# A change to a kernel

A Trainium2 kernel in Tile. Each change is traced through the code before it is run; then its result is given, and at the end why.

## The inputs

From the reference program:

~~~python
D_MODEL = 1024
BATCH = 1
SEQ = 512
DEPTH = 2
N_MIXERS = 2
N_HGRN_LAYERS = (DEPTH + 1) // 2
N_DSA_LAYERS = DEPTH // 2
HGRN_EXPAND = 128
HGRN_HEADS = D_MODEL // HGRN_EXPAND
HGRN_DK = HGRN_EXPAND
HGRN_DV = D_MODEL // HGRN_HEADS
HGRN_CHUNK = 32
ATT_HEADS = 16
ATT_HEAD_DIM = D_MODEL // ATT_HEADS
ATT_KV_HEADS = 2
ATT_GROUP = ATT_HEADS // ATT_KV_HEADS
IDX_HEADS = 8
IDX_HEAD_DIM = 64
TOPK_MAX = 256
Q_BLOCK = 128
DSA_SPLITS = (ATT_HEADS * ATT_HEAD_DIM, ATT_KV_HEADS * ATT_HEAD_DIM, ATT_KV_HEADS * ATT_HEAD_DIM,
              IDX_HEADS * IDX_HEAD_DIM, IDX_HEAD_DIM, IDX_HEADS)
DSA_IN_WIDTH = sum(DSA_SPLITS)
REL_BUCKETS = 32
REL_MAX_DIST = 128
D_FF = 2816
CONV_WIDTH = 3
EPS = 1e-6
NEG_BIG = -1e30
TINY = 1e-30
kernel_name = "hybrid_hgrn2_dsa_convffn_trunk"
_drawn_inputs = setup_inputs
def setup_inputs(seed: int = 0) -> dict:
    key = jax.random.key(seed)
    ks = jax.random.split(key, 16)
    D = D_MODEL
    def dense(k, shape, fan_in):
        return jax.random.normal(k, shape, jnp.float32) * fan_in ** -0.5
    return {
        "x": jax.random.normal(ks[0], (BATCH, SEQ, D), jnp.float32),
        "attn_norm": 1.0 + 0.05 * jax.random.normal(ks[1], (DEPTH, D), jnp.float32),
        "ffn_norm": 1.0 + 0.05 * jax.random.normal(ks[2], (DEPTH, D), jnp.float32),
        "hgrn_w_in": dense(ks[3], (N_HGRN_LAYERS, D, 4 * D), D),
        "hgrn_w_out": dense(ks[4], (N_HGRN_LAYERS, D, D), D),
        "hgrn_gate_norm": 1.0 + 0.05 * jax.random.normal(ks[5], (N_HGRN_LAYERS, HGRN_DV), jnp.float32),
        "hgrn_lower_bounds": 0.1 * jax.random.normal(ks[6], (N_HGRN_LAYERS, D), jnp.float32),
        "dsa_w_in": dense(ks[7], (N_DSA_LAYERS, D, DSA_IN_WIDTH), D),
        "dsa_w_out": dense(ks[8], (N_DSA_LAYERS, D, D), D),
        "rel_bias": 0.1 * jax.random.normal(ks[9], (REL_BUCKETS, ATT_HEADS), jnp.float32),
        "ffn_w_up": dense(ks[10], (DEPTH, D, 2 * D_FF), D),
        "ffn_conv_w": dense(ks[11], (DEPTH, CONV_WIDTH, 2 * D_FF), CONV_WIDTH),
        "ffn_conv_b": 0.01 * jax.random.normal(ks[12], (DEPTH, 2 * D_FF), jnp.float32),
        "ffn_w_down": dense(ks[13], (DEPTH, D_FF, D), D_FF),
        "final_norm": 1.0 + 0.05 * jax.random.normal(ks[14], (D,), jnp.float32),
    }
def setup_inputs(seed=0):
    import zlib
    import numpy as np
    out = dict(_drawn_inputs(seed))
    spreads = {}
    factors = {'rel_bias': 5.201, 'ffn_conv_b': 4.448}
    for name, (base, spread) in spreads.items():
        noise = np.random.default_rng([zlib.crc32(name.encode()), seed]).standard_normal(out[name].shape)
        drawn = base * np.exp(spread * noise) if base else spread * noise
        out[name] = __import__('jax').numpy.asarray(drawn.astype(out[name].dtype))
    for name, factor in factors.items():
        out[name] = (out[name] * factor).astype(out[name].dtype)
    return out
~~~

## The kernel

This version passes the check below. Parts that the changes do not touch are left out, as marked.

~~~python
from contextlib import ExitStack
import concourse.bass as bass
import concourse.tile as tile
from concourse import mybir
from concourse._compat import with_exitstack
from concourse.masks import make_identity
F32 = mybir.dt.float32
F32R = mybir.dt.float32r
BF16 = mybir.dt.bfloat16
U8 = mybir.dt.uint8
AF = mybir.ActivationFunctionType
ALU = mybir.AluOpType
PSUM = bass.MemoryType.PSUM
DRAM = bass.MemoryType.DRAM
P = 128
D = 1024
T = 512
KB = D // P
TT = T // P
EPS = 1e-6
NEG = -1e30
TINY = 1e-30
DFF = 2816
FB = DFF // P
NH = 8
AH = 16
BAND = 384
LEVELS = (4, 8, 16)
REL_BUCKETS = 32
REL_MAX = 128
START, RATE, LEV = 3.8, 0.55, 1.25
@with_exitstack
def trunk(ctx: ExitStack, tc: tile.TileContext, xT, vecs, convs, hgrn_w_in, hgrn_w_out, dsa_w_in, dsa_w_out,
          rel_bias, ffn_w_up, ffn_w_down, c_masks, c_onehot, out, dbg=None, stop=99):
    nc = tc.nc
    dbg = dbg or {}
    ctx.enter_context(tc.manual_schedule(engines={mybir.EngineType.PE}))
    const = ctx.enter_context(tc.tile_pool(name="const", bufs=1))
    wraw = ctx.enter_context(tc.tile_pool(name="wraw", bufs=3))
    wsp = ctx.enter_context(tc.tile_pool(name="wsp", bufs=3))
    ps = ctx.enter_context(tc.tile_pool(name="ps", bufs=8, space=PSUM))
    dram = ctx.enter_context(tc.tile_pool(name="dram", bufs=1, space=DRAM))
    def bank(name):
        return ps.tile([P, 512], F32, name=name, tag="bank")
    def show(key, ap):
        if key in dbg:
            nc.sync.dma_start(dbg[key], ap)
    xp = ctx.enter_context(tc.tile_pool(name="xp", bufs=1))
    hT = xp.tile([P, KB, T], F32, name="hT")
    xh = xp.tile([P, KB, T], F32R, name="xh")
    xl = xp.tile([P, KB, T], F32R, name="xl")
    nrm = ctx.enter_context(tc.tile_pool(name="nrm", bufs=2))
    cols = const.tile([P, 49], F32, name="cols")
    nc.scalar.dma_start(cols, vecs)
    gn_col = cols[:, 48:49]
    ident = const.tile([P, P], F32, name="ident")
    make_identity(nc, ident)
    convc = const.tile([P, 2, 4, 2 * FB], F32, name="convc")
    ones = const.tile([P, 2], F32, name="ones")
    nc.vector.memset(ones, 1.0)
    warm = const.tile([P, 2], F32, name="warm")
    nc.scalar.activation(warm, ones, AF.Exp)
    half = const.tile([P, 4], F32, name="half")
    nc.gpsimd.memset(half, -0.5)
    ones_r = const.tile([P, P], F32R, name="ones_r")
    nc.vector.memset(ones_r.bitcast(F32), 1.0)
    wb = bank("wb")
    for _ in range(8):
        nc.tensor.matmul(wb, ones_r, ones_r[:, None, :].to_broadcast([P, 4, P]), start=True, stop=True)
    rstd_c = const.tile([P, TT], F32, name="rstd_c")
    rstd_r = const.tile([P, T], F32, name="rstd_r")
    far = const.tile([P, AH], F32, name="far")
    sqa = const.tile([P, T], F32, name="sqa")
    Z = dram.tile([AH, P, BAND], F32, name="Z")
    def gain(base, k):
        return cols[:, base + k:base + k + 1]
    def late_constants():
        yield 6.0
        raw = wraw.tile([P, 1024], F32, name="wr", tag="wr")
# ... lines 80 to 82 left out
        for i in range(3):
            nc.vector.tensor_copy(pairs[:, i], mk[:, None, i * 64:i * 64 + 64].to_broadcast([P, TT, 64]))
        nc.scalar.dma_start(convc.rearrange("p l w b -> p (l w b)"), convs)
        nc.scalar.dma_start(far, bass.AP(tensor=rel_bias.tensor, offset=rel_bias.offset + (REL_BUCKETS - 1) * AH,
                                         ap=[[0, P], [1, AH]]))
        rb, oneh = raw[:REL_BUCKETS, 1000:1000 + AH], raw[:REL_BUCKETS, 576:576 + BAND]
        nc.scalar.dma_start(rb, rel_bias)
        nc.scalar.dma_start(oneh, c_onehot)
        yield 6.0
        pz = bank("pz")
        nc.tensor.matmul(pz[:AH, :BAND], rb, oneh, start=True, stop=True)
        bz = mk[:AH, :BAND]
        nc.vector.tensor_copy(bz[:, :256], pz[:AH, :256])
        nc.vector.memset(bz[:, 256:], NEG)
        nc.scalar.dma_start(Z, bz[:, None, :].to_broadcast([AH, P, BAND]))
    def split_gain(base, k):
        nc.scalar.activation(xh[:, k, :], hT[:, k, :], AF.Copy, scale=gain(base, k))
        nc.vector.scalar_tensor_tensor(xl[:, k, :], hT[:, k, :], gain(base, k), xh[:, k, :].bitcast(F32),
                                       op0=ALU.mult, op1=ALU.subtract)
    lo_engine = [nc.vector]
    def split(dst_h, dst_l, src, lo=nc.vector, hi=None):
        if hi:
            hi.tensor_copy(dst_h, src)
        else:
            nc.scalar.activation(dst_h, src, AF.Copy)
        lo.tensor_tensor(dst_l, src, dst_h.bitcast(F32), op=ALU.subtract)
    def wunit(src, nk, n, first=False, dst=None):
        raw = wraw.tile([P, 1024], F32, name="wr", tag="wr")
        rv = raw[:, :nk * n].rearrange("p (k n) -> p k n", k=nk)
        nc.sync.dma_start(rv, src.rearrange("(k p) n -> p k n", p=P))
        if dst:
            hi, lo = (a.rearrange("p a b -> p (a b)") for a in dst)
        else:
            hi = wsp.tile([P, 1024], F32R, name="whi", tag="whi")
            lo = wsp.tile([P, 1024], F32R, name="wlo", tag="wlo")
        split(hi[:, :nk * n], lo[:, :nk * n], raw[:, :nk * n], lo_engine[0], nc.vector if first else None)
        return (hi[:, :nk * n].rearrange("p (k n) -> p k n", k=nk),
                lo[:, :nk * n].rearrange("p (k n) -> p k n", k=nk))
    def mm3(o, ah, al, bh, bl, start, stop):
        nc.tensor.matmul(o, ah, bh, start=start, stop=False)
        nc.tensor.matmul(o, ah, bl, start=False, stop=False)
        nc.tensor.matmul(o, al, bh, start=False, stop=stop)
    def proj_T(w, c0, n=P, hook=None):
        wh, wl = wunit(w[:, c0:c0 + n], KB, n)
        o = bank("pj")
        for k in range(KB):
            mm3(o[:n], wh[:, k, :], wl[:, k, :], xh[:, k, :], xl[:, k, :], k == 0, k == KB - 1)
            yield 0.65
            if hook and k in hook:
                hook[k]()
        return o
    side, done = [], set()
    def add_side(gen, rate=1.0):
        side.append([gen, rate, 0.0])
    def step(e):
        c = next(e[0], None)
        if c is None:
            side.remove(e)
        else:
            e[2] -= c
    def weave(gen):
        for c in gen:
            for e in list(side):
                e[2] += c * e[1]
                while e in side and e[2] > 0:
                    step(e)
    def drain(until=lambda: False):
        while side and not until():
            step(side[0])
            side.append(side.pop(0)) if side else None
    def square(n, pool=None):
        if n == 0:
            nc.scalar.activation(sqa, hT[:, n, :], AF.Square)
        else:
            sq = pool.tile([P, T], F32, name="sq", tag="tmp", bufs=3) if pool else nrm.tile([P, T], F32, name="sq", bufs=1)
            nc.scalar.activation(sq, hT[:, n, :], AF.Square)
            (nc.gpsimd if pool else nc.vector).tensor_tensor(sqa, sqa, sq, op=ALU.add)
    def after_block(base, n):
        if base is not None:
            split_gain(base, n)
        square(n)
        if base is None:
            add_side(turn_out(n))
    def turn_out(n):
        nc.scalar.activation(hT[:, n, :], hT[:, n, :], AF.Copy, scale=gain(40, n))
        yield 4.0 + 1.2 * (n % 4)
        pt = bank("pt")
        for t in range(TT):
            nc.tensor.transpose(pt[:, t * P:(t + 1) * P], hT[:, n, t * P:(t + 1) * P], ident)
        nc.scalar.activation(hT[:, n, :], pt, AF.Copy)
        yield 0.5
    def norm_chain(wait=3.6):
# ... lines 175 to 178 left out
        dg = nrm.tile([P, T], F32, name="sq", bufs=1).rearrange("p (a b) -> p a b", b=P)
        ms = nrm.tile([P, TT], F32, name="ms")
# ... lines 181 to 192 left out
    def rows():
        assert f"rows{len(norms)}" in done
        return rstd_r
    def out_proj(w, nk, bh, bl, base, need=None, pre=(), groups=((0, 4), (4, 2), (6, 1), (7, 1))):
        pre = list(pre)
        for n0, nn in groups:
            acc = [bank("px") for _ in range(nn)]
            step_k = 8 // nn
            for k0 in range(0, nk, step_k):
                kn = min(step_k, nk - k0)
                wh, wl = pre.pop(0) if pre else wunit(w[k0 * P:(k0 + kn) * P, n0 * P:(n0 + nn) * P], kn, nn * P)
                for kk in range(kn):
                    k = k0 + kk
                    if need:
                        need(k)
                    for n in range(nn):
                        mm3(acc[n], wh[:, kk, n * P:(n + 1) * P], wl[:, kk, n * P:(n + 1) * P],
                            bh[:, k, :], bl[:, k, :], k == 0, k == nk - 1)
                        yield 0.65
            for n in range(nn):
                nc.vector.tensor_tensor(hT[:, n0 + n, :], acc[n], hT[:, n0 + n, :], op=ALU.add)
                after_block(base, n0 + n)
    def last_blocks(w, nk, bh, bl):
        parts = []
        for hf in range(2):
# ... lines 218 to 234 left out
    def leave(hf, n, acc, cs):
        h, s2 = hT[:, 6 + n, cs], nrm.tile([P, T], F32, name="sq", bufs=1)[:, :256]
# ... lines 237 to 244 left out
        pt, pq = leaving[hf], leaving["pq", hf]
# ... lines 246 to 254 left out
        ms = nrm.tile([P, TT], F32, name="ms")
# ... lines 256 to 265 left out
    def ffn(l, next_base):
        with tc.tile_pool(name=f"ff{l}", bufs=1) as fp, tc.tile_pool(name=f"fw{l}", bufs=2) as fw:
            ah = fp.tile([P, FB, T], F32R, name="ah")
            al = fp.tile([P, FB, T], F32R, name="al")
            ub = [fp.tile([P, T + 2], F32, name=f"ub{i}") for i in range(4)]
            for u in ub:
                nc.gpsimd.memset(u[:, 0:2], 0.0)
            def conv(o, b, i):
                u = ub[i]
                nc.vector.tensor_tensor(u[:, 2:], o, rows(), op=ALU.mult)
                c = fw.tile([P, T], F32, name="c", bufs=4)
                cc = [convc[:, l, w, b:b + 1] for w in range(4)]
                nc.scalar.activation(c, u[:, 2:], AF.Identity, scale=cc[2], bias=cc[3])
                nc.vector.scalar_tensor_tensor(c, u[:, 1:T + 1], cc[1], c, op0=ALU.mult, op1=ALU.add)
                nc.vector.scalar_tensor_tensor(c, u[:, 0:T], cc[0], c, op0=ALU.mult, op1=ALU.add)
                return c
            def finish(j, pg, pu):
                g = conv(pg, j, (2 * j) % 4)
                nc.scalar.activation(g, g, AF.Silu)
                u = conv(pu, FB + j, (2 * j + 1) % 4)
                nc.vector.tensor_tensor(g, g, u, op=ALU.mult)
                split(ah[:, j, :], al[:, j, :], g)
            def up():
                pend = None
                for j in range(FB):
                    pg = yield from proj_T(ffn_w_up[l], j * P)
                    if pend:
                        finish(*pend)
                    pu = yield from proj_T(ffn_w_up[l], DFF + j * P)
                    pend = (j, pg, pu)
                yield 0
                finish(*pend)
# ... lines 298 to 307 left out
    hg = sh.enter_context(tc.tile_pool(name="hg", bufs=1))
    hw = sh.enter_context(tc.tile_pool(name="hw", bufs=2))
    masks = hg.tile([P, len(LEVELS), P], U8, name="masks")
    pairs = hg.tile([P, 3, TT, 64], U8, name="pairs")
    vN = hg.tile([P, TT, D], F32, name="vN")
    oh = hg.tile([P, NH, T], F32R, name="oh")
    ol = hg.tile([P, NH, T], F32R, name="ol")
    lb_e = hg.tile([P, NH], F32, name="lb_e")
    lb = hg.tile([P, NH], F32, name="lb")
    omlb = hg.tile([P, NH], F32, name="omlb")
    lbr = hg.tile([P, NH], F32, name="lbr")
    bl = cols[:, 32:40]
    def lower_bound():
        nc.vector.tensor_tensor(lb_e, bl, bl, op=ALU.subtract)
        nc.scalar.activation(lb_e, lb_e, AF.Exp)
        nc.vector.reciprocal(lbr, lb_e)
        nc.vector.tensor_tensor(lb_e, lb_e, lbr, op=ALU.mult)
        nc.vector.tensor_tensor(lb, lb_e, lb_e, op=ALU.subtract)
        nc.vector.tensor_scalar(omlb, lb, -1.0, 1.0, op0=ALU.mult, op1=ALU.add)
# ... lines 327 to 362 left out
    def values_out():
        for t in range(TT):
            nc.scalar.activation(vN[:, t, :512], vacc[t], AF.Copy, scale=rstd_c[:, t:t + 1])
    heads = {}
    def fq(h):
        hs = slice(h, h + 1)
        pf = yield from proj_T(w_in, D + h * P)
        f = hw.tile([P, T], F32, name="f", bufs=3)
        k = hw.tile([P, T], F32, name="k", bufs=3)
        def forget():
            fr = hw.tile([P, T], F32, name="fr", tag="tmp", bufs=3)
            nc.vector.tensor_tensor(fr, pf, rows(), op=ALU.mult)
            nc.scalar.activation(f, fr, AF.Sigmoid)
            nc.scalar.activation(k, fr, AF.Sigmoid, scale=-1.0)
            nc.vector.tensor_scalar(f, f, omlb[:, hs], lb[:, hs], op0=ALU.mult, op1=ALU.add)
            nc.vector.tensor_scalar(f, f, TINY, None, op0=ALU.max)
            nc.vector.tensor_scalar(k, k, omlb[:, hs], None, op0=ALU.mult)
            if h == 0:
                values_out()
        pq = yield from proj_T(w_in, h * P, hook={3: forget})
        q = hw.tile([P, T], F32, name="q", bufs=3)
        nc.vector.tensor_tensor(q, pq, rows(), op=ALU.mult)
        heads[h] = [q, f, k]
    def gate(h):
        pg = yield from proj_T(w_in, 3 * D + h * P)
        g = hw.tile([P, T], F32, name="g")
        nc.vector.tensor_tensor(g, pg, rows(), op=ALU.mult)
        gs = hw.tile([P, T], F32, name="gs", tag="tmp", bufs=3)
        nc.scalar.activation(gs, g, AF.Sigmoid)
        nc.gpsimd.tensor_tensor(g, g, gs, op=ALU.mult)
        heads[h].append(g)
    def recur(h):
        q, f, k = heads[h]
        Sd = hw.tile([P, TT, P], F32, name="Sd")
        S1 = hw.tile([P, 2, P], F32, name="S1")
        S2 = hw.tile([P, 2, 256], F32, name="S2")
        qf = hw.tile([P, T], F32, name="qf")
        nc.vector.tensor_tensor(qf, q, f, op=ALU.mult)
        w = [hw.tile([P, T], F32, name=f"w{i}", tag="tmp", bufs=3) for i in range(3)]
        q2, k2, f2 = (a.rearrange("p (n two) -> p n two", two=2) for a in (qf, k, f))
        q4, k4 = (a.rearrange("p (n four) -> p n four", four=4) for a in (qf, k))
        ftree = hw.tile([P, T], F32, name="ftree")
# ... lines 405 to 429 left out
        wp = []
        for i, n in enumerate((512, 512, 256)):
            wh = hw.tile([P, n], F32R, name=f"wh{i}", bufs=1)
            wl = hw.tile([P, n], F32R, name=f"wl{i}", bufs=1)
# ... lines 434 to 452 left out
        while m < T:
# ... lines 454 to 474 left out
            if m in (16, 32):
                kc = hw.tile([P, 256], F32, name="kc")
# ... lines 477 to 505 left out
        sq = hw.tile([P, P], F32, name="sqo")
        so = hw.tile([P, TT], F32, name="so")
# ... lines 508 to 510 left out
        ro = hw.tile([P, TT], F32, name="ro")
        nc.gpsimd.tensor_tensor(ro, so, half, op=ALU.pow)
        y = hw.tile([P, TT, P], F32, name="y")
# ... lines 514 to 518 left out
        pt = bank("pt")
# ... lines 520 to 523 left out
        nc.vector.scalar_tensor_tensor(g, pt, gn_col, g, op0=ALU.mult, op1=ALU.mult)
# ... lines 525 to 539 left out
    def need(k):
        drain(lambda: k in done)
    weave(out_proj(hgrn_w_out[0], KB, oh, ol, 16, need))
    assert not side
    show("oh", oh.bitcast(F32))
    sh.close()
    show("h1", hT)
    if stop <= 1:
        return
    ffn(0, 8)
    show("h2", hT)
    if stop <= 2:
        return
    w_in = dsa_w_in[0]
    O_K, O_V, O_QI = D, D + P, D + 2 * P
    O_KI = O_QI + 512
    with ExitStack() as sx:
        ds_ = sx.enter_context(tc.tile_pool(name="ds", bufs=1))
        bias = ds_.tile([P, AH, T], F32, name="bias")
        qh = ds_.tile([P, KB, T], F32R, name="qh")
        ql = ds_.tile([P, KB, T], F32R, name="ql")
        kh = [ds_.tile([P, T], F32R, name=f"kh{i}") for i in range(2)]
        kl = [ds_.tile([P, T], F32R, name=f"kl{i}") for i in range(2)]
        rows2 = (slice(0, 64), slice(64, 128))
        def stack(b, src, lo):
            a, c = qh[:, b, :], ql[:, b, :]
            top_, bot = rows2
            nc.scalar.activation(a[top_], src[top_], AF.Copy)
            nc.scalar.activation(c[bot], src[bot], AF.Copy)
            lo.tensor_tensor(a[bot], src[top_], a[top_].bitcast(F32), op=ALU.subtract)
            lo.tensor_tensor(c[top_], src[bot], c[bot].bitcast(F32), op=ALU.subtract)
        vh = ds_.tile([P, 3, 2, 192], F32R, name="vh")
        vl = ds_.tile([P, 3, 2, 192], F32R, name="vl")
        vf = ds_.tile([P, 3, 2, 192], F32, name="vf")
        sel = [None] + [ds_.tile([P, (t + 1) * P], BF16, name=f"sel{t}") for t in range(1, TT)]
        identb = ds_.tile([P, P], BF16, name="identb")
        wN = ds_.tile([P, TT, 8], F32, name="wN")
        scs = ds_.tile([P, 9 * P], F32, name="scs")
        sc = [None, scs[:, 7 * P:], scs[:, 4 * P:7 * P], scs[:, :4 * P]]
        m8 = ds_.tile([P, TT, 8], F32, name="m8")
        with ExitStack() as sy:
            iy = sx.enter_context(tc.tile_pool(name="iy", bufs=1))
            ix = sy.enter_context(tc.tile_pool(name="ix", bufs=1))
            ki_h = ix.tile([P, T], F32R, name="ki_h")
            ki_l = ix.tile([P, T], F32R, name="ki_l")
            def scaled(o, n=P, c=1.0):
                tmp = iy.tile([P, T], F32, name="tmp")
                if n < P:
                    nc.vector.tensor_tensor(tmp[:n], o[:n], rows()[:n], op=ALU.mult)
                    return tmp
                nc.scalar.activation(tmp[:n], o[:n], AF.Copy, scale=c)
                nc.gpsimd.tensor_tensor(tmp[:n], tmp[:n], rows()[:n], op=ALU.mult)
                return tmp
            kw = []
            def kw_evac(o):
                tmp = scaled(o, 72)
                for r in (slice(0, 64), slice(64, 128)):
                    nc.scalar.activation(ki_h[r], tmp[:64], AF.Copy)
                nc.vector.tensor_tensor(ki_l[:64], tmp[:64], ki_h[:64].bitcast(F32), op=ALU.subtract)
                nc.vector.tensor_tensor(ki_l[64:], tmp[:64], ki_h[:64].bitcast(F32), op=ALU.subtract)
                kw.append(tmp)
            def kw_weights():
                tmp = kw.pop()
                pw = bank("pw")
                for t in range(TT):
                    nc.tensor.transpose(pw[:, t * 72:(t + 1) * 72], tmp[:72, t * P:(t + 1) * P], ident[:72, :72])
                for t in range(TT):
                    nc.vector.tensor_scalar(wN[:, t, :], pw[:, t * 72 + 64:(t + 1) * 72], 8 ** -0.5 * 64 ** -0.5,
                                            rstd_c[:, t:t + 1], op0=ALU.mult, op1=ALU.mult)
            def setup():
                yield 7.0
                nc.sync.dma_start(bias[:, :, 256:],
                                  bass.AP(tensor=Z.tensor, offset=Z.offset + 127,
                                          ap=[[BAND - 1, P], [P * BAND, AH], [1, 256]]))
                nc.vector.tensor_copy(identb, ident)
                for a in (vh.bitcast(F32), vl.bitcast(F32), vf):
                    nc.gpsimd.memset(a, 0.0)
                for h in range(0, AH, 4):
                    nc.scalar.activation(bias[:, h:h + 4, :256], far[:, h:h + 4, None].to_broadcast([P, 4, 256]), AF.Copy)
                    yield 3.0
            def head_in():
                pk = yield from proj_T(w_in, O_KI, 72)
                for b in range(4):
                    o = yield from proj_T(w_in, O_QI + b * P,
                                          hook=({7: lambda: kw_evac(pk)}, {2: kw_weights}, None, None)[b])
                    lo_engine[0] = nc.gpsimd
                    stack(4 + b, o, nc.vector)
            def dots():
                for t in range(1, TT):
                    w = (t + 1) * P
                    ts_ = slice(t * P, (t + 1) * P)
                    for b in range(4):
                        o = [bank("pi") for _ in range(2)]
                        for r in (slice(0, P), None):
                            for e in range(2):
                                r_ = r or rows2[e]
                                nc.tensor.matmul(o[e][:, :w], (qh, ql)[e][r_, 4 + b, ts_], (ki_h if r else ki_l)[r_, :w],
                                                 start=bool(r), stop=not r)
                        yield 0.22 * (t + 1)
                        for e in range(2):
                            i = 2 * b + e
                            if i == 0:
                                nc.vector.tensor_scalar(sc[t], o[e][:, :w], 0.0, wN[:, t, 0:1],
                                                        op0=ALU.max, op1=ALU.mult)
                            else:
                                r_ = ix.tile([P, T], F32, name="relu", bufs=2)
                                nc.scalar.activation(r_[:, :w], o[e][:, :w], AF.Relu)
                                nc.vector.scalar_tensor_tensor(sc[t], r_[:, :w], wN[:, t, i:i + 1], sc[t],
                                                               op0=ALU.mult, op1=ALU.add)
                    nc.gpsimd.affine_select(sc[t][:, w - P:], sc[t][:, w - P:], pattern=[[-1, P]], base=0,
                                            channel_multiplier=1, compare_op=ALU.is_ge, fill=NEG)
                    done.add(f"sc{t}")
                    if t == 1:
                        add_side(top((1,)), 0.4)
            def top(ts):
                while any(f"sc{t}" not in done for t in ts):
                    yield 0.5
                for r in range(16):
                    for t in ts:
                        nc.vector.max(m8[:, t, :], sc[t])
                    for t in ts:
                        nc.vector.match_replace(sc[t], m8[:, t, :], sc[t], -3e38)
                    yield sum(2 * (0.065 + (t + 1) * P / 960) for t in ts)
                for t in ts:
                    nc.vector.tensor_scalar(sel[t], sc[t], -2e38, NEG, op0=ALU.is_gt, op1=ALU.mult)
                    done.add(f"sel{t}")
                if 3 not in ts:
                    add_side(top((2, 3)), 0.55)
            def k_out(pk):
                tmp = scaled(pk)
                for g in range(2):
                    r, r_ = rows2[g], rows2[1 - g]
                    split(kh[g][r], kl[g][r], tmp[r], nc.gpsimd)
                    nc.scalar.activation(kh[g][r_], kh[g][r].bitcast(F32), AF.Copy)
                    nc.scalar.activation(kl[g][r_], kl[g][r].bitcast(F32), AF.Copy)
            def v_out():
                tmp = kw.pop()
                pt = bank("pt")
                for s in range(TT):
                    nc.tensor.transpose(pt[:, s * P:(s + 1) * P], tmp[:, s * P:(s + 1) * P], ident)
                ptv = pt.rearrange("p (s g c) -> p s g c", s=TT, g=2)
                split(vh[:, :, :, 64:128], vl[:, :, :, 64:128], ptv[:, :3])
                nc.scalar.activation(vf[:, :2, :, 64:128], ptv[:, :2], AF.Copy)
                nc.scalar.activation(vf[:, 2, :, 64:128], ptv[:, 3], AF.Copy)
            def rest_in():
                pk = yield from proj_T(w_in, O_K)
                pv = yield from proj_T(w_in, O_V, hook={3: lambda: k_out(pk)})
                for b in range(KB):
                    lo_engine[0] = nc.vector if b >= 6 else nc.gpsimd
                    o = yield from proj_T(w_in, b * P, hook={3: lambda: kw.append(scaled(pv)), 7: v_out}
                                          if b == 0 else None)
                    tmp = scaled(o, P, 0.125)
                    stack(b, tmp, nc.gpsimd)
                    done.add(f"q{b}")
                done.add("q8")
            add_side(norm_chain())
            add_side(setup())
# ... lines 697 to 699 left out
            for c in rest:
                weave([c])
                if "q1" in done and "sc3" in done:
                    break
        at = sx.enter_context(tc.tile_pool(name="at", bufs=2))
        pth = xh.rearrange("p k t -> p (k t)")
        ptl = xl.rearrange("p k t -> p (k t)")
        p3s = at.tile([P, 1280], F32, name="p3s", bufs=1)
        probs = {}
        def masked(b, e):
            return scs[:, e * T:e * T + T]
        def mask3(b):
            if b < KB and f"m{b}" not in done:
                done.add(f"m{b}")
                for e in range(2):
                    nc.gpsimd.tensor_tensor(masked(b, e), bias[:, 2 * b + e, :], sel[3], op=ALU.add)
        def scores(u):
            hf, b = u
            g = b // 4
            tiles = (2 * hf, 2 * hf + 1)
            if hf == 0:
                pb = [bank("pl") for _ in range(2)]
                ps_ = {(t, e): pb[e][:, t * 256:t * 256 + 256] for t in tiles for e in range(2)}
            else:
                ps_ = {}
            mx = [at.tile([P, 2], F32, name="mx", bufs=6) for e in range(2)]
            L = [[None, None], [None, None]]
            def products(t):
                w = (t + 1) * P
                wp = max(w, 256)
                ts_ = slice(t * P, t * P + P)
                if hf:
                    for e in range(2):
                        ps_[t, e] = bank("pl")
                if t == 3:
                    mask3(b)
                elif t:
                    for e in range(2):
                        nc.tensor.matmul(ps_[t, e][:, :w], identb, sel[t], start=True, stop=False)
                for k_, r in ((kh, None), (kl, rows2)):
                    for e in range(2):
                        r_ = r[e] if r else slice(0, P)
                        nc.tensor.matmul(ps_[t, e][:, :wp], (qh, ql)[e][r_, b, ts_], k_[g][r_, :wp],
                                         start=t in (0, 3) and k_ is kh, stop=k_ is kl)
            def biased(j, t):
                w = (t + 1) * P
                for e in range(2):
                    L[e][j] = at.tile([P, 384 + j * P], F32, name=f"L{j}", bufs=4)
                    nc.vector.tensor_tensor_reduce(L[e][j][:, :w], ps_[t, e][:, :w],
                                                   masked(b, e) if t == 3 else bias[:, 2 * b + e, (3 - t) * P:],
                                                   scale=1.0,
                                                   scalar=-3e38, op0=ALU.add, op1=ALU.max,
                                                   accum_out=mx[e][:, j:j + 1])
            for j, t in enumerate(tiles):
                products(t)
                if hf:
                    biased(j, t)
                yield 1.2 * max(t, 1) / 3
            if hf == 0:
                for j, t in enumerate(tiles):
                    biased(j, t)
            for e in range(2):
                nm = at.tile([P, 2], F32, name="nm", bufs=4)
                sm = at.tile([P, 2], F32, name="sm", bufs=4)
                rs = at.tile([P, 2], F32, name="rs", bufs=4)
                nc.vector.tensor_scalar(nm, mx[e], -1.0, None, op0=ALU.mult)
                for j, t in enumerate(tiles):
                    l = L[e][j][:, :(t + 1) * P]
                    nc.scalar.activation(l, l, AF.Exp, bias=nm[:, j:j + 1], accum_out=sm[:, j:j + 1])
                nc.vector.reciprocal(rs, sm)
                for j, t in enumerate(tiles):
                    l = L[e][j][:, :(t + 1) * P]
                    if t == 3:
                        nc.gpsimd.tensor_tensor(l, l, rs[:, j:j + 1].to_broadcast([P, T]), op=ALU.mult)
                    else:
                        nc.vector.tensor_scalar(l, l, rs[:, j:j + 1], None, op0=ALU.mult)
            probs[u] = L
            if {"sel3", "q8"} <= done:
                later = [c for f, c in units[units.index(u) + 1:] if f]
                mask3(later[0] if later else KB)
        def mixv(u):
            hf, b = u
            kv = b // 4
            L = probs.pop(u)
            ns = 2 * hf + 1
            pf = []
            slots = []
            for e in range(2):
                slot = slots_used[0] % 4 * 768
                slots_used[0] += 1
                slots.append(slot)
                if hf:
                    p3 = p3s[:, 768 + slot // 6:768 + slot // 6 + P]
                else:
                    p3 = p3s[:, e * 384:e * 384 + 384]
                for s0 in range(0, ns + 1, 2):
                    pt = bank("pt")
                    for s in (s0, s0 + 1):
                        for j in range(2):
                            if s < ns or j == 1:
                                c = (s - s0) * 256 + (j * P if s < ns else 0)
                                nc.tensor.transpose(pt[:, c:c + P], L[e][j][:, s * P:(s + 1) * P], ident)
                    n = 256 * min(2, ns - s0)
                    c = slice(slot + s0 * 256, slot + s0 * 256 + n)
                    if hf == 0:
                        nc.scalar.activation(p3, pt[:, :384], AF.Copy)
                    else:
                        split(pth[:, c], ptl[:, c], pt[:, :n])
                        if s0 + 1 == ns:
                            nc.scalar.activation(p3, pt[:, 256:384], AF.Copy)
                    yield 0.4
                pf.append(p3)
            yield None
            o = bank("pav")
            for e in range(2):
                c = slice(64, 192) if e == 0 else slice(0, 128)
                if hf == 0:
                    nc.tensor.matmul(o[:, :256], vf[:, 0, kv, c], pf[e][:, :256], start=e == 0, stop=False)
                    yield 0.43
                else:
                    for s in range(ns):
                        sl = slice(slots[e] + s * 256, slots[e] + s * 256 + 256)
                        mm3(o[:, :256], vh[:, s, kv, c], vl[:, s, kv, c], pth[:, sl], ptl[:, sl],
                            e == 0 and s == 0, False)
                        yield 0.33
                nc.tensor.matmul(o[:, P:256], vf[:, 1 + hf, kv, c], pf[e][:, -P:], start=False, stop=e == 1)
                yield 0.22
            c = slice(hf * 256, hf * 256 + 256)
            split(qh[:, b, c], ql[:, b, c], o[:, :256])
        slots_used = [0]
        units = [(0, b) for b in range(6)]
        for b in range(KB):
            units += [(1, b)] + ([(0, 6 + b)] if b < 2 else [])
        DEPTH = 2
        def attend():
            late = ()
            for i in range(-DEPTH, len(units) + 1):
                if i == 0:
                    yield 5.0
                m = mixv(units[i]) if 0 <= i < len(units) else iter(())
                for c in m:
                    if c is None:
                        break
                    yield c
                if i == len(units) - 1:
                    prefetch()
                if i + DEPTH < len(units):
                    hf, b = units[i + DEPTH]
                    while ("sel3" if hf else "sel1") not in done or f"q{KB if hf else min(b + 2, KB)}" not in done:
                        yield 0.3
                    yield from scores((hf, b))
                yield from late
                late = ()
                if i >= 0 and i < len(units):
                    if units[i][0]:
                        late = m
# ... lines 856 to 858 left out
        def prefetch():
            pre.append(wunit(dsa_w_out[0][:2 * P, :4 * P], 2, 4 * P))
            pre.append(wunit(dsa_w_out[0][2 * P:4 * P, :4 * P], 2, 4 * P))
        att = attend()
        add_side(att, 1.5)
        weave(rest)
        lo_engine[0] = nc.vector
        side[:] = [e for e in side if e[0] is not att]
        weave(att)
        assert not side
        show("oT", qh.bitcast(F32))
        weave(out_proj(dsa_w_out[0], KB, qh, ql, 24, pre=pre))
    show("h3", hT)
    if stop <= 3:
        return
    ffn(1, None)
    drain()
def laid_out(i):
    import numpy as np
    rows = [i["attn_norm"].reshape(-1, P), i["ffn_norm"].reshape(-1, P), i["hgrn_lower_bounds"].reshape(-1, P),
            i["final_norm"].reshape(-1, P), i["hgrn_gate_norm"].reshape(-1, P)]
    conv = np.concatenate([i["ffn_conv_w"], i["ffn_conv_b"][:, None]], 1).reshape(-1, P)
    a = {"xT": i["x"][0].T.reshape(KB, P, T).transpose(1, 0, 2), "vecs": np.concatenate(rows).T, "convs": conv.T}
    for n in ("hgrn_w_in", "hgrn_w_out", "dsa_w_in", "dsa_w_out", "rel_bias", "ffn_w_up", "ffn_w_down"):
        a[n] = i[n]
    return {n: np.ascontiguousarray(v) for n, v in a.items()}
def constants():
    import math
    import numpy as np
    i = np.arange(P)
    masks = np.zeros((P, len(LEVELS), P), np.float32)
    for l, m in enumerate(LEVELS):
        s, t = i[:, None] // m, i[None, :] // m
        masks[:, l, :] = (s % 2 == 0) & (t == s + 1)
# ... lines 893 to 901 left out
    onehot = (bucket[None, :] == np.arange(REL_BUCKETS)[:, None]).astype(np.float32)
    return {"c_masks": masks, "c_onehot": onehot}
def kernel(**inputs):
    import numpy as np
# ... lines 906 to 909 left out
    for name, a in {**laid_out({n: np.asarray(v) for n, v in inputs.items()}), **constants()}.items():
        arrays[f"in_{name}_dram"] = a
        args.append(nc.dram_tensor(f"in_{name}_dram", a.shape, mybir.dt.from_np(a.dtype), kind="ExternalInput").ap())
    args.append(nc.dram_tensor("out_0_dram", (1, T, D), F32, kind="ExternalOutput").ap())
# ... lines 914 to 918 left out
~~~

## The check

Each version is built for the chip and then run in the instruction-level simulator with its race detector on. The run must end, and the outputs must be finite and agree with the reference within bounds. A version can fail by a data race, a semaphore race, a deadlock, NaN or inf, wrong values, a read of memory that it has not written, or a refusal by the build. The simulator fills memory that was never written with NaN and refuses most reads of bytes that still belong to an earlier tile. Tile gives a tile its slot at its first write; tiles of one tag take their slots in the order in which the code first writes them, while other ready work may be reordered; a deadlock over slots is found when the kernel is built.

## Change 1, to the kernel above

~~~diff
--- before.py
+++ after.py
@@ -29,6 +29,13 @@
 REL_BUCKETS = 32
 REL_MAX = 128
 START, RATE, LEV = 3.8, 0.55, 1.25
+class Halves:
+    def __getitem__(self, at):
+        p, k, c = at
+        n = KB // 2
+        if isinstance(k, slice):
+            return self.tiles[k.start // n][p, k.start % n:k.start % n + k.stop - k.start, c]
+        return self.tiles[k // n][p, k % n, c]
 @with_exitstack
 def trunk(ctx: ExitStack, tc: tile.TileContext, xT, vecs, convs, hgrn_w_in, hgrn_w_out, dsa_w_in, dsa_w_out,
           rel_bias, ffn_w_up, ffn_w_down, c_masks, c_onehot, out, dbg=None, stop=99):
@@ -47,8 +54,12 @@
             nc.sync.dma_start(dbg[key], ap)
     xp = ctx.enter_context(tc.tile_pool(name="xp", bufs=1))
     hT = xp.tile([P, KB, T], F32, name="hT")
-    xh = xp.tile([P, KB, T], F32R, name="xh")
-    xl = xp.tile([P, KB, T], F32R, name="xl")
+    xs = ctx.enter_context(tc.tile_pool(name="xs", bufs=4))
+    xh, xl = Halves(), Halves()
+    def new_x():
+        for x in (xh, xl):
+            x.tiles = [xs.tile([P, KB // 2, T], F32R, name="x", tag="x") for _ in range(2)]
+    new_x()
     nrm = ctx.enter_context(tc.tile_pool(name="nrm", bufs=2))
     cols = const.tile([P, 49], F32, name="cols")
     nc.scalar.dma_start(cols, vecs)
@@ -92,8 +103,8 @@
         pz = bank("pz")
         nc.tensor.matmul(pz[:AH, :BAND], rb, oneh, start=True, stop=True)
         bz = mk[:AH, :BAND]
-        nc.vector.tensor_copy(bz[:, :256], pz[:AH, :256])
-        nc.vector.memset(bz[:, 256:], NEG)
+        nc.vector.tensor_scalar(bz[:, :256], pz[:AH, :256], -1.0, None, op0=ALU.mult)
+        nc.vector.memset(bz[:, 256:], -NEG)
         nc.scalar.dma_start(Z, bz[:, None, :].to_broadcast([AH, P, BAND]))
     def split_gain(base, k):
         nc.scalar.activation(xh[:, k, :], hT[:, k, :], AF.Copy, scale=gain(base, k))
@@ -568,9 +579,7 @@
             nc.scalar.activation(c[bot], src[bot], AF.Copy)
             lo.tensor_tensor(a[bot], src[top_], a[top_].bitcast(F32), op=ALU.subtract)
             lo.tensor_tensor(c[top_], src[bot], c[bot].bitcast(F32), op=ALU.subtract)
-        vh = ds_.tile([P, 3, 2, 192], F32R, name="vh")
-        vl = ds_.tile([P, 3, 2, 192], F32R, name="vl")
-        vf = ds_.tile([P, 3, 2, 192], F32, name="vf")
+        vf = ds_.tile([P, TT, 2, 192], F32, name="vf")
         sel = [None] + [ds_.tile([P, (t + 1) * P], BF16, name=f"sel{t}") for t in range(1, TT)]
         identb = ds_.tile([P, P], BF16, name="identb")
         wN = ds_.tile([P, TT, 8], F32, name="wN")
@@ -612,10 +621,10 @@
                                   bass.AP(tensor=Z.tensor, offset=Z.offset + 127,
                                           ap=[[BAND - 1, P], [P * BAND, AH], [1, 256]]))
                 nc.vector.tensor_copy(identb, ident)
-                for a in (vh.bitcast(F32), vl.bitcast(F32), vf):
-                    nc.gpsimd.memset(a, 0.0)
+                nc.gpsimd.memset(vf, 0.0)
                 for h in range(0, AH, 4):
-                    nc.scalar.activation(bias[:, h:h + 4, :256], far[:, h:h + 4, None].to_broadcast([P, 4, 256]), AF.Copy)
+                    nc.scalar.activation(bias[:, h:h + 4, :256], far[:, h:h + 4, None].to_broadcast([P, 4, 256]),
+                                         AF.Copy, scale=-1.0)
                     yield 3.0
             def head_in():
                 pk = yield from proj_T(w_in, O_KI, 72)
@@ -630,11 +639,10 @@
                     ts_ = slice(t * P, (t + 1) * P)
                     for b in range(4):
                         o = [bank("pi") for _ in range(2)]
-                        for r in (slice(0, P), None):
+                        for k_ in (ki_h, ki_l):
                             for e in range(2):
-                                r_ = r or rows2[e]
-                                nc.tensor.matmul(o[e][:, :w], (qh, ql)[e][r_, 4 + b, ts_], (ki_h if r else ki_l)[r_, :w],
-                                                 start=bool(r), stop=not r)
+                                nc.tensor.matmul(o[e][:, :w], (qh, ql)[e][:, 4 + b, ts_], k_[:, :w],
+                                                 start=k_ is ki_h, stop=k_ is ki_l)
                         yield 0.22 * (t + 1)
                         for e in range(2):
                             i = 2 * b + e
@@ -661,7 +669,7 @@
                         nc.vector.match_replace(sc[t], m8[:, t, :], sc[t], -3e38)
                     yield sum(2 * (0.065 + (t + 1) * P / 960) for t in ts)
                 for t in ts:
-                    nc.vector.tensor_scalar(sel[t], sc[t], -2e38, NEG, op0=ALU.is_gt, op1=ALU.mult)
+                    nc.vector.tensor_scalar(sel[t], sc[t], -2e38, -NEG, op0=ALU.is_gt, op1=ALU.mult)
                     done.add(f"sel{t}")
                 if 3 not in ts:
                     add_side(top((2, 3)), 0.55)
@@ -677,10 +685,7 @@
                 pt = bank("pt")
                 for s in range(TT):
                     nc.tensor.transpose(pt[:, s * P:(s + 1) * P], tmp[:, s * P:(s + 1) * P], ident)
-                ptv = pt.rearrange("p (s g c) -> p s g c", s=TT, g=2)
-                split(vh[:, :, :, 64:128], vl[:, :, :, 64:128], ptv[:, :3])
-                nc.scalar.activation(vf[:, :2, :, 64:128], ptv[:, :2], AF.Copy)
-                nc.scalar.activation(vf[:, 2, :, 64:128], ptv[:, 3], AF.Copy)
+                nc.scalar.activation(vf[:, :, :, 64:128], pt.rearrange("p (s g c) -> p s g c", s=TT, g=2), AF.Copy)
             def rest_in():
                 pk = yield from proj_T(w_in, O_K)
                 pv = yield from proj_T(w_in, O_V, hook={3: lambda: k_out(pk)})
@@ -688,7 +693,7 @@
                     lo_engine[0] = nc.vector if b >= 6 else nc.gpsimd
                     o = yield from proj_T(w_in, b * P, hook={3: lambda: kw.append(scaled(pv)), 7: v_out}
                                           if b == 0 else None)
-                    tmp = scaled(o, P, 0.125)
+                    tmp = scaled(o, P, -0.125)
                     stack(b, tmp, nc.gpsimd)
                     done.add(f"q{b}")
                 done.add("q8")
@@ -702,9 +707,6 @@
                 if "q1" in done and "sc3" in done:
                     break
         at = sx.enter_context(tc.tile_pool(name="at", bufs=2))
-        pth = xh.rearrange("p k t -> p (k t)")
-        ptl = xl.rearrange("p k t -> p (k t)")
-        p3s = at.tile([P, 1280], F32, name="p3s", bufs=1)
         probs = {}
         def masked(b, e):
             return scs[:, e * T:e * T + T]
@@ -722,7 +724,7 @@
                 ps_ = {(t, e): pb[e][:, t * 256:t * 256 + 256] for t in tiles for e in range(2)}
             else:
                 ps_ = {}
-            mx = [at.tile([P, 2], F32, name="mx", bufs=6) for e in range(2)]
+            mn = [at.tile([P, 2], F32, name="mn", bufs=6) for e in range(2)]
             L = [[None, None], [None, None]]
             def products(t):
                 w = (t + 1) * P
@@ -736,10 +738,9 @@
                 elif t:
                     for e in range(2):
                         nc.tensor.matmul(ps_[t, e][:, :w], identb, sel[t], start=True, stop=False)
-                for k_, r in ((kh, None), (kl, rows2)):
+                for k_ in (kh, kl):
                     for e in range(2):
-                        r_ = r[e] if r else slice(0, P)
-                        nc.tensor.matmul(ps_[t, e][:, :wp], (qh, ql)[e][r_, b, ts_], k_[g][r_, :wp],
+                        nc.tensor.matmul(ps_[t, e][:, :wp], (qh, ql)[e][:, b, ts_], k_[g][:, :wp],
                                          start=t in (0, 3) and k_ is kh, stop=k_ is kl)
             def biased(j, t):
                 w = (t + 1) * P
@@ -748,50 +749,35 @@
                     nc.vector.tensor_tensor_reduce(L[e][j][:, :w], ps_[t, e][:, :w],
                                                    masked(b, e) if t == 3 else bias[:, 2 * b + e, (3 - t) * P:],
                                                    scale=1.0,
-                                                   scalar=-3e38, op0=ALU.add, op1=ALU.max,
-                                                   accum_out=mx[e][:, j:j + 1])
+                                                   scalar=3e38, op0=ALU.add, op1=ALU.min,
+                                                   accum_out=mn[e][:, j:j + 1])
             for j, t in enumerate(tiles):
                 products(t)
                 if hf:
                     biased(j, t)
-                yield 1.2 * max(t, 1) / 3
+                yield (0.47, 0.66, 0.87, 0.92)[t]
             if hf == 0:
                 for j, t in enumerate(tiles):
                     biased(j, t)
+            sm = at.tile([P, 2, 2], F32, name="sm", bufs=4)
+            rs = at.tile([P, 2, 2, 64], F32, name="rs", bufs=4)
             for e in range(2):
-                nm = at.tile([P, 2], F32, name="nm", bufs=4)
-                sm = at.tile([P, 2], F32, name="sm", bufs=4)
-                rs = at.tile([P, 2], F32, name="rs", bufs=4)
-                nc.vector.tensor_scalar(nm, mx[e], -1.0, None, op0=ALU.mult)
                 for j, t in enumerate(tiles):
                     l = L[e][j][:, :(t + 1) * P]
-                    nc.scalar.activation(l, l, AF.Exp, bias=nm[:, j:j + 1], accum_out=sm[:, j:j + 1])
-                nc.vector.reciprocal(rs, sm)
-                for j, t in enumerate(tiles):
-                    l = L[e][j][:, :(t + 1) * P]
-                    if t == 3:
-                        nc.gpsimd.tensor_tensor(l, l, rs[:, j:j + 1].to_broadcast([P, T]), op=ALU.mult)
-                    else:
-                        nc.vector.tensor_scalar(l, l, rs[:, j:j + 1], None, op0=ALU.mult)
-            probs[u] = L
+                    nc.scalar.activation(l, l, AF.Exp, bias=mn[e][:, j:j + 1], scale=-1.0, accum_out=sm[:, j, e:e + 1])
+            nc.vector.reciprocal(rs, sm[:, :, :, None].to_broadcast([P, 2, 2, 64]))
+            probs[u] = L, rs
             if {"sel3", "q8"} <= done:
                 later = [c for f, c in units[units.index(u) + 1:] if f]
                 mask3(later[0] if later else KB)
         def mixv(u):
             hf, b = u
             kv = b // 4
-            L = probs.pop(u)
+            L, rs = probs.pop(u)
             ns = 2 * hf + 1
-            pf = []
-            slots = []
+            n = (ns + 1) * 256
+            px = xs.tile([P, 2, n], F32, name=f"px{hf}", tag="x")
             for e in range(2):
-                slot = slots_used[0] % 4 * 768
-                slots_used[0] += 1
-                slots.append(slot)
-                if hf:
-                    p3 = p3s[:, 768 + slot // 6:768 + slot // 6 + P]
-                else:
-                    p3 = p3s[:, e * 384:e * 384 + 384]
                 for s0 in range(0, ns + 1, 2):
                     pt = bank("pt")
                     for s in (s0, s0 + 1):
@@ -799,34 +785,24 @@
                             if s < ns or j == 1:
                                 c = (s - s0) * 256 + (j * P if s < ns else 0)
                                 nc.tensor.transpose(pt[:, c:c + P], L[e][j][:, s * P:(s + 1) * P], ident)
-                    n = 256 * min(2, ns - s0)
-                    c = slice(slot + s0 * 256, slot + s0 * 256 + n)
-                    if hf == 0:
-                        nc.scalar.activation(p3, pt[:, :384], AF.Copy)
-                    else:
-                        split(pth[:, c], ptl[:, c], pt[:, :n])
-                        if s0 + 1 == ns:
-                            nc.scalar.activation(p3, pt[:, 256:384], AF.Copy)
-                    yield 0.4
-                pf.append(p3)
+                    if s0 + 1 == ns:
+                        nc.tensor.transpose(pt[:, 384:], rs[:, e].rearrange("p a b -> p (a b)"), ident)
+                    nc.scalar.activation(px[:, e, s0 * 256:s0 * 256 + 512], pt, AF.Copy)
+                    yield 0.45
             yield None
             o = bank("pav")
             for e in range(2):
                 c = slice(64, 192) if e == 0 else slice(0, 128)
-                if hf == 0:
-                    nc.tensor.matmul(o[:, :256], vf[:, 0, kv, c], pf[e][:, :256], start=e == 0, stop=False)
+                for s in range(ns):
+                    nc.tensor.matmul(o[:, :256], vf[:, s, kv, c], px[:, e, s * 256:s * 256 + 256],
+                                     start=e == 0 and s == 0, stop=False)
                     yield 0.43
-                else:
-                    for s in range(ns):
-                        sl = slice(slots[e] + s * 256, slots[e] + s * 256 + 256)
-                        mm3(o[:, :256], vh[:, s, kv, c], vl[:, s, kv, c], pth[:, sl], ptl[:, sl],
-                            e == 0 and s == 0, False)
-                        yield 0.33
-                nc.tensor.matmul(o[:, P:256], vf[:, 1 + hf, kv, c], pf[e][:, -P:], start=False, stop=e == 1)
+                nc.tensor.matmul(o[:, P:256], vf[:, ns, kv, c], px[:, e, n - 256:n - P], start=False, stop=e == 1)
                 yield 0.22
             c = slice(hf * 256, hf * 256 + 256)
-            split(qh[:, b, c], ql[:, b, c], o[:, :256])
-        slots_used = [0]
+            on = at.tile([P, 2, P], F32, name="on", bufs=2)
+            nc.vector.tensor_tensor(on, o[:, :256].rearrange("p (a b) -> p a b", b=P), px[:, :, n - P:], op=ALU.mult)
+            split(qh[:, b, c], ql[:, b, c], on.rearrange("p a b -> p (a b)"))
         units = [(0, b) for b in range(6)]
         for b in range(KB):
             units += [(1, b)] + ([(0, 6 + b)] if b < 2 else [])
@@ -835,6 +811,8 @@
             late = ()
             for i in range(-DEPTH, len(units) + 1):
                 if i == 0:
+                    while "q8" not in done:
+                        yield 0.3
                     yield 5.0
                 m = mixv(units[i]) if 0 <= i < len(units) else iter(())
                 for c in m:
@@ -867,6 +845,7 @@
         weave(att)
         assert not side
         show("oT", qh.bitcast(F32))
+        new_x()
         weave(out_proj(dsa_w_out[0], KB, qh, ql, 24, pre=pre))
     show("h3", hT)
     if stop <= 3:
~~~

### Trace

1. The diff, hunk by hunk.
   - `Halves` maps `[p, k, c]` onto two half tiles.
   - `xh`/`xl` become four `[P, 4, 512]` F32R tiles, pool `xs`, tag `x`, bufs 4, made by `new_x()`.
   - `Z` is filled with the negated bias and `-NEG`.
   - `vh`, `vl` go; `vf` becomes `[P, 4, 2, 192]`. `far` is copied with scale -1.
   - The second matmul of `dots` and of `products` uses all 128 rows.
   - `sel` is multiplied by `-NEG`; `q` is scaled by -0.125.
   - `pth`, `ptl`, `p3s` go. `mx` becomes `mn` with min. `sm` is `[P,2,2]`, `rs` is `[P,2,2,64]`.
   - `mixv` writes `px` (tag `x`), transposes `rs` into the spare bank columns, and normalises into `on`.
   - `attend` waits for `q8` at i = 0; `new_x()` runs before the last projection.

2. Does `Halves` index correctly? n = 4. k = 0 gives tiles[0] index 0, k = 3 gives tiles[0] index 3, k = 4 gives tiles[1] index 0, k = 7 gives tiles[1] index 3. A slice inside a half, such as 4:6, gives tiles[1] 0:2. Every printed use is a three-part index with integer k. Uses in left-out lines cannot be checked. `proj_T` fetches through the shared object, so swapping `.tiles` reaches all closures.

3. Do the slots of tag `x` rotate safely? Each x tile takes 4*512*4 = 8192 bytes. `px` takes 2*512*4 = 4096 bytes for hf 0 and 2*1024*4 = 8192 for hf 1, so all fit. The four x tiles hold all slots until their last reader, the matmuls of `proj_T` for b = 7 in `rest_in`. The first `px` write lies in `mixv(units[0])`. The code around it is `while "q8" not in done: yield 0.3`, and `done.add("q8")` follows the b = 7 projection. Hence no old x tile is read after the first `px` in trace order.

4. Could the `q8` wait spin for ever? `att` is a side generator during `weave(rest)`, and it yields positive costs, so `weave` leaves its inner loop. `rest` reaches `q8` by itself, since nothing in it waits for `att`. Then `weave(att)` resumes with `q8` present. During i = -2 and -1 only `scores` run, and those write no `px`.

5. How many `px` live together? At trip i, `mixv(i)` writes its `px`, `scores(i+2)` follows, then `yield from late` finishes a deferred `mixv(i-1)`. Two or three are live against 4 slots. The fifth `px` needs the first one's matmuls and the `on` product, all traced earlier, so no cycle forms. Lines 856 to 858 are left out, but the second halves cannot be postponed beyond that by any printed line.

6. What of the last generation? `new_x()` runs after `weave(att)`. `out_proj` first writes xh tile 0, xl tile 0, then at n = 4 xh tile 1, xl tile 1, which differs from the `tile()` order; slots follow first writes and every `px` has finished readers by then. Each tile is fully written at k = 0..7 before `ffn(1)` reads it.

7. Are all columns of `pt` written before the 512-wide copy? For hf 0, ns = 1, s0 = 0: s = 0 writes 0:128 and 128:256, s = 1 with j = 1 writes 256:384, and s0+1 == ns adds 384:512. For hf 1, ns = 3: s0 = 0 writes 0, 128, 256, 384; s0 = 2 writes s = 2 at 0 and 128, s = 3 at 256, and the reciprocals at 384. All four blocks are covered every time. `L[e][0]` is read to column 384 for t = 2, its exact width; `L[e][1]` to 512 for t = 3.

8. Do the product slices match? n is 512 or 1024. `n - 256:n - P` is 256:384 or 768:896, the last key tile of q tile j = 1, paired with `vf[:, ns]` (1 or 3). s runs 0..ns-1 at s*256. Only the first matmul, e = 0 and s = 0, has start, and it covers 256 columns, so the later `o[:, P:256]` accumulates on bits already set. `vf` columns 64:192 put head 0 on partitions 0..63 with zeros below; 0:128 puts head 1 on 64..127.

9. `rs[:, e]` looks like an axis error: does it pick the query tile instead of the head? `sm[:, j, e:e + 1]` is indexed [j, e], so `rs` is [query, j, e, 64]. `rs[:, e]` indeed picks j = e, and its 128 columns are head 0 sixty-four times, then head 1. Transposed, partition p holds the reciprocal of head p//64. Thus `px[:, j, n-P:]` is query tile j, exactly what `on[p, j, q]` multiplies with `o` viewed as `(a b)`. The axes agree.

10. Signs: q gives -qk, `bias` from `Z` and `far` gives -bias, and the masks give +1e30. `sel` is nonzero where `sc` was not replaced, as before. The row minimum is therefore minus the old maximum. `Exp` with scale -1 and bias `mn` evaluates exp(mn - l), at most 1. Masked entries give exp(-1e30) = 0, even at 2e30, so there is no overflow. `k` and `v` keep their sign. `scalar=3e38` starts a min above 2e30. Whether every builder form takes min there is not shown, but `ALU.min` replaces `ALU.max` in the same ALU stage.

11. Are both halves of the low keys written? `ki_l[:64]` and `ki_l[64:]` are both written; `kl[g][r]` comes from `split` and `kl[g][r_]` from the copy. The query stack holds the high part on one half and the low part on the other, so the full contraction adds low times low, a more exact product. PSUM regions and flags stay as they were.

12. Buffers: `rs`, one per unit, lives from `scores(u)` to the first half of `mixv(u)`: three units against 4; `sm`, also one per unit, is last read inside `scores(u)`. `L0` and `L1` use 2 per unit, 4 slots, and `mixv(i)` transposes precede `scores(i+2)`. `mn` has 6 and is used at once. `on` is read by `split` right away.

13. Operands: `on` has one PSUM input and one SBUF input on VectorE; the Trainium skill's PSUM page allows at most one tensor input from PSUM there. `vf` and `px` are both F32 in the matmul. GpSimd touches only SBUF. Negating `pz` reads PSUM on VectorE. Overwriting `qh[:, b, c]` follows the scores reading those columns, since `scores(u)` precedes `mixv(u)`, and Tile tracks that dependency.

14. Space: -9216 (`vh`, `vl`), +1536 (`vf`), -5120 (`p3s`), about +4096 (`rs`), +2048 (`on`); `xs` equals the old 32768. The total shrinks.

15. Weighing: no printed fault remains. The riskiest access is the first `px` write into a slot of the old x tiles, closed by `while "q8" not in done`. The residual risks are left-out uses of `xh` and the min reduction. The forecast is a pass.

Verdict before the run: it passes the check (chance of passing: 87 in 100).

### Result

The version passed the check. It also gave the right result on a Trainium2 chip.

## Why change 1 passed

A near version deadlocked:

~~~text
DeadlockException: Deadlock detected!
Tile px0_5902 (needed by I-5908, InstActivation from kernel.py::790) is waiting for a slot of tag 'x' of pool 'xs' (bufs=4); all of that tag's slots are held by x_78, x_79, x_80, x_81.
Tile whi_6978 (needed by I-6980, InstActivation from kernel.py::118) is waiting for a slot of tag 'whi' (without tag= or offset=, a tile's tag is its name) of pool 'wsp' (bufs=3); all of that tag's slots are held by whi_5931, whi_6024, whi_6117.
[cut]
~~~

From that version to this one:

~~~diff
--- before.py
+++ after.py
@@ -812,4 +812,6 @@
             for i in range(-DEPTH, len(units) + 1):
                 if i == 0:
+                    while "q8" not in done:
+                        yield 0.3
                     yield 5.0
                 m = mixv(units[i]) if 0 <= i < len(units) else iter(())
~~~

The break point is the slots of tag `x`. Pool `xs` has bufs=4, and the four half tiles behind `xh` and `xl` fill it until the last `proj_T` of `rest_in` has read them. `px` uses the same tag, so its first write needs one of those slots.

`att` runs as a side of `weave(rest)`. The readiness test asks only for `sel1` and `q{min(b+2, KB)}` in the hf = 0 units, so `scores` of units 0 and 1 pass once `sel1` and `q3` are done. Without the wait, `mixv(units[0])` is then written into the stream while later projections still have to read x.

The near version differs only in lacking `while "q8" not in done`. Its message shows `px0_5902` waiting on `x_78` to `x_81`, and `whi_6978` waiting on three held `whi` slots. The rest of the cycle is likely: PE is under `manual_schedule`, so the matmuls reading `px` stand ahead of projection matmuls. Those projections must run before the x and `whi` slots are free.

The rule comes from the message and the stated slot behaviour: when all of its tag's slots are held, a tile waits until one of the holders is released. With the wait, `done.add("q8")` follows every reading projection, so the old x tiles can be released before `px`. The near version gave no program; this one passed and was right on a chip.

The trace in hindsight. The forecast was right. Steps 3 and 4 decided it: x tiles fill all four slots, the first `px` follows `q8`, and `weave(rest)` reaches `q8` unaided.

Step 5 says "Two or three are live"; the printed order gives two, `px` of unit i and the deferred one of i-1. Step 12 says "three units against 4" for `rs`; it is two, since the first half of `mixv(i)` is traced before `scores(i+2)`. Neither changes the outcome.

Step 5 also rested on left-out lines of `attend`, and step 2 on left-out uses of `xh`. The pass settles both, and the min reduction of step 10. The byte terms of step 14 recount correctly, to a fall of 6656 bytes per partition.

To carry over. When a new tile is put under the tag of long-lived tiles in a kernel that interleaves generators with PE in code order, find the last reader of the old tiles and check that a condition places the first new write after it in the emitted order.
